# A change to a kernel

A Trainium2 kernel in raw Bass. Each change is traced through the code before it is run; then its result is given, and at the end why.

## The inputs

From the reference program:

~~~python
D_MODEL = 1024
BATCH = 1
SEQ = 512
DEPTH = 2
DEC_BATCH = 8
DEC_SEQ = 4
PAST_LEN = 256
PAGE_SIZE = 128
N_MIXERS = 2
CONV_EXPAND = 2
D_CONV = CONV_EXPAND * D_MODEL
CONV_WIDTH = 31
CONV_STATE = CONV_WIDTH - 1
N_HEADS = 16
HEAD_DIM = D_MODEL // N_HEADS
N_KV_GROUPS = 4
HEADS_PER_GROUP = N_HEADS // N_KV_GROUPS
D_ATTN = N_HEADS * HEAD_DIM
D_KV = N_KV_GROUPS * HEAD_DIM
CMP_BLOCK = 32
CMP_STRIDE = 16
CMP_HIDDEN = 2 * HEAD_DIM
SEL_BLOCK = 64
N_SELECT = 16
WINDOW = 512
N_BRANCH = 3
N_KV_SLOTS = 6
N_PAGED_SLOTS = 4
Q_BLOCK = 64
NSA_IN = 2 * D_ATTN + N_KV_SLOTS * D_KV + N_BRANCH * N_HEADS
N_CONV_LAYERS = (DEPTH + 1) // 2
N_NSA_LAYERS = DEPTH // 2
NORM_EPS = 1e-6
FORCE_SCORE = 1e4
kernel_name = "conformer_conv_nsa_hybrid_step"
_drawn_inputs = setup_inputs
def setup_inputs(seed: int = 0) -> dict:
    key = jax.random.key(seed)
    ks = jax.random.split(key, 24)
    nrm = lambda k, shape, sc: jax.random.normal(k, shape, jnp.float32) * sc
    n_pages = PAST_LEN // PAGE_SIZE
    n_used = DEC_BATCH * n_pages
    n_pool = (5 * n_used + 3) // 4
    perm = jax.random.permutation(ks[0], n_pool)
    page_table = perm[:n_used].reshape(DEC_BATCH, n_pages).astype(jnp.int32)
    win_keep = min(WINDOW, PAST_LEN)
    return {
        "x_prompt": nrm(ks[1], (BATCH, SEQ, D_MODEL), 1.0),
        "x_sample": nrm(ks[2], (DEC_BATCH, DEC_SEQ, D_MODEL), 1.0),
        "cache_kv": nrm(ks[3], (N_NSA_LAYERS, n_pool, PAGE_SIZE, N_PAGED_SLOTS, N_KV_GROUPS, HEAD_DIM), 1.0),
        "state_kv_win": nrm(ks[4], (N_NSA_LAYERS, DEC_BATCH, win_keep, 2, N_KV_GROUPS, HEAD_DIM), 1.0),
        "state_conv": nrm(ks[5], (N_CONV_LAYERS, DEC_BATCH, CONV_STATE, D_CONV), 0.5),
        "page_table": page_table,
        "norm_g": 1.0 + nrm(ks[6], (DEPTH, D_MODEL), 0.02),
        "final_norm_g": 1.0 + nrm(ks[7], (D_MODEL,), 0.02),
        "conv_w_in": nrm(ks[8], (N_CONV_LAYERS, D_MODEL, 3 * D_CONV), D_MODEL ** -0.5),
        "conv_dw_w": nrm(ks[9], (N_CONV_LAYERS, CONV_WIDTH, D_CONV), CONV_WIDTH ** -0.5),
        "conv_dw_b": nrm(ks[10], (N_CONV_LAYERS, D_CONV), 0.02),
        "conv_ln_g": 1.0 + nrm(ks[11], (N_CONV_LAYERS, D_CONV), 0.02),
        "conv_ln_b": nrm(ks[12], (N_CONV_LAYERS, D_CONV), 0.02),
        "conv_w_out": nrm(ks[13], (N_CONV_LAYERS, D_CONV, D_MODEL), D_CONV ** -0.5),
        "nsa_w_in": nrm(ks[14], (N_NSA_LAYERS, D_MODEL, NSA_IN), D_MODEL ** -0.5),
        "nsa_w_out": nrm(ks[15], (N_NSA_LAYERS, D_ATTN, D_MODEL), D_ATTN ** -0.5),
        "nsa_cmp_pe": nrm(ks[16], (N_NSA_LAYERS, 2, CMP_BLOCK, HEAD_DIM), 0.1),
        "nsa_cmp_w1": nrm(ks[17], (N_NSA_LAYERS, 2, CMP_BLOCK, HEAD_DIM, CMP_HIDDEN), (CMP_BLOCK * HEAD_DIM) ** -0.5),
        "nsa_cmp_w2": nrm(ks[18], (N_NSA_LAYERS, 2, CMP_HIDDEN, HEAD_DIM), CMP_HIDDEN ** -0.5),
    }
def setup_inputs(seed=0):
    import zlib
    import numpy as np
    out = dict(_drawn_inputs(seed))
    spreads = {}
    factors = {'final_norm_g': 2.865,
     'conv_dw_b': 3.995,
     'conv_ln_g': 7.023,
     'conv_ln_b': 8.0,
     'nsa_cmp_pe': 3.658}
    for name, (base, spread) in spreads.items():
        noise = np.random.default_rng([zlib.crc32(name.encode()), seed]).standard_normal(out[name].shape)
        drawn = base * np.exp(spread * noise) if base else spread * noise
        out[name] = jnp.asarray(drawn.astype(out[name].dtype))
    for name, factor in factors.items():
        out[name] = (out[name] * factor).astype(out[name].dtype)
    return out
~~~

## The kernel

This version passes the check below. Parts that the changes do not touch are left out, as marked.

~~~python
import numpy as np
import concourse.bass as bass
from concourse import mybir
from contextlib import ExitStack
F32 = mybir.dt.float32
F32R = mybir.dt.float32r
I32 = mybir.dt.int32
ACT = mybir.ActivationFunctionType
ALU = mybir.AluOpType
AX = mybir.AxisListType
P = 128
D = 1024
KT = D // P
NP_, NS_ = 512, 32
T = NP_ + NS_
TA = 256
TB = T - TA
Q = T // 4
SEQS, STEPS = 8, 4
DC = 2048
CT = DC // P
TAPS = 31
STATE = TAPS - 1
PTAPS = 4
PTAPS_LAST = 24
NSH = 4
NCG = 4
GW = NP_ + PTAPS_LAST - NSH
BTAPS = 6
MTAPS = 3
ATAPS = TAPS - PTAPS - BTAPS - MTAPS
ASTEPS = ATAPS - 1
BSTEPS = BTAPS + 2
# ... lines 34 to 40 left out
CSUB = CSTRIDE // 2
# ... lines 42 to 46 left out
VTOK = 2 * GROUPS * HD + GL
VH = VTOK // 2
FT_KV, FT_Q, FT_Z = 8, 8, 8
FT = FT_KV + FT_Q + FT_Z
NKEY = PAST + NS_
BASE = 16512
def kept_steps_to(c):
    return BSTEPS * c + 1 if isinstance(c, int) and c == CT - 1 else BSTEPS * (c + 1)
def reaches(i, n):
    return not isinstance(i, int) or i >= n
SAMPLE_WIN = 8
def unit(u):
    m = u // 4
    return u % 4 // 2, m // 2, 2 * (m % 2) + u % 2
def slope_of(i, r):
# ... lines 62 to 65 left out
def build(nc, io):
    ctx = ExitStack()
    with ctx:
        def at(name, shape, offset, dt=F32):
            return nc.alloc_sbuf_tensor_at(name, shape, dt, offset=offset)
        def sem(name):
            return ctx.enter_context(nc.semaphore(name))
        ROW = T * 4
        o = BASE
        X = at("X", [P, KT, T], o); o += KT * ROW
        SM = o; o += 12288
        HR = o; o += KT * ROW
        W1R = o; o += 16384
        G0 = o; o += 2 * KT * ROW
        G1 = o
        NR = 229344 - 4 * ROW
# ... lines 82 to 84 left out
        gains = at("gains", [P, 3, KT], s); s += 96
        lng = at("lng", [P, CT], s); s += 64
        lnb = at("lnb", [P, CT], s); s += 64
        SMT = s
        taps = at("taps", [P, CT, 32], s); s += CT * 128
# ... lines 90 to 97 stand in the diff
        ringAh = at("ringAh", [P, 3, KT, P], W1R, F32R)
        diag = at("diag", [P, 2, PTAPS // NSH, NCG, 32], W1R + 3 * KT * P * 4)
        diag_last = at("diag_last", [P, PTAPS_LAST // NSH, NCG, 32], W1R)
        C = at("C", [P, CT, T], G0)
        s = G1
        Z1 = at("Z1", [P, CT, T], s); s += CT * ROW
        ringA = at("ringA", [P, 2, 3, KT, P], s); RINGA = s
        ringAl = at("ringAl", [P, 2, 3, KT, P], s, F32R)
        s += 2 * 3 * KT * P * 4
        VS = at("VS", [P, CT, SEQS, STATE + STEPS], s); s += CT * SEQS * (STATE + STEPS) * 4
        VP = at("VP", [P, 2, STATE + NP_], s); s += 2 * 2176
        sig = at("sig", [P, 2, T], s); s += 2 * ROW
        acc = at("acc", [P, NP_], s); s += NP_ * 4
# ... lines 111 to 117 stand in the diff
        Ch = at("Ch", [P, CT, T], G1, F32R)
        Cl = at("Cl", [P, CT, T], G0, F32R)
# ... lines 120 to 126 stand in the diff
        s += 2 * NP_ * 4
        rowsel = at("rowsel", [NS_, 2, P], s)
        vcs = at("vcs", [P, GROUPS * HD], s); s += GROUPS * HD * 4
        assert s <= VSR + 17408
        s = VSR + 17408
# ... lines 132 to 137 left out
        KKm = at("KKm", [P, 2, CSUB, GROUPS * 32 + 2], NR)
        cmpm = at("cmpm", [P, CSUB, SEQS * GROUPS, 16], G0)
        S = at("S", [P, 4, NP_], s); s += 4 * NP_ * 4
        assert s <= NR - 2048
        cache_cmp = at("cache_cmp", [P, 2, SEQS * GROUPS, P], G1)
        cache_sel = at("cache_sel", [P, SEQS, NPG, 4 * P], G1)
        s = RINGA - 2048
        KTm = at("KTm", [P, 2, 2, T], s); s += 4 * ROW
# ... lines 146 to 170 left out
        PTA = at("PTA", [P, 2, 2, 2, 2, P], HR)
        PTB = at("PTB", [P, 2, 4, 2, P], HR + 8 * 2 * P * 4)
# ... lines 173 to 207 left out
        ps = ctx.enter_context(nc.psum_tensor("ps", [P, 8, 512], F32))
        def halves(i):
            return ((ps[:, 2 * i, 0:TA], slice(0, TA)), (ps[:, 2 * i + 1, 0:TB], slice(TA, T)))
        def prompt_of(i):
            return ps[:, 2 * i:2 * i + 2, 0:TA]
        def windows(ap, n):
            return bass.AP(ap.tensor, ap.offset, [list(ap.ap[0]), [1, NSH], [1, n]])
        def sample_of(i):
            return ps[:, 2 * i + 1, TA:TB]
# ... lines 217 to 222 left out
        g_in = sem("g_in")
        wA_in = [sem(f"wA_in{i}") for i in range(2)]
        wC_in = [sem(f"wC_in{i}") for i in range(3)]
# ... lines 226 to 228 left out
        squared = sem("squared")
        sq_summed = sem("sq_summed")
# ... lines 231 to 238 left out
        x_again = sem("x_again")
        wAh_ready = sem("wAh_ready")
        wAl_ready = sem("wAl_ready")
        diag_ready = sem("diag_ready")
        taps_done = sem("taps_done")
        ones_set = sem("ones_set")
        gate_done = sem("gate_done")
        lin_done = sem("lin_done")
        z_done = sem("z_done")
        sig_ready = sem("sig_ready")
        z_kept = sem("z_kept")
        tail_kept = sem("tail_kept")
        tap_set = sem("tap_set")
        v_ready = sem("v_ready")
        near_set = sem("near_set")
        near_step = sem("near_step")
        mid_set = sem("mid_set")
        mid_sum = sem("mid_sum")
        kept_step = sem("kept_step")
        pool_step = sem("pool_step")
# ... lines 259 to 266 left out
        wCh_ready = sem("wCh_ready")
# ... lines 268 to 373 left out
        def _(sp):
# ... lines 375 to 383 left out
            sp.dma_start(taps[:], io["taps"]).then_inc(wrep_in, 16)
            for j in range(NCG):
                src = io["taps"][32 * j:32 * j + 32]
                n = CT * 32 - NSH + 1
                sp.dma_start(wrep[:, j].rearrange("p t k -> p (t k)")[:, 0:n], windows(src, n)).then_inc(wrep_in, 16)
            src = io["ident"][0:32, 0:32]
            sp.dma_start(istack[:], bass.AP(src.tensor, src.offset, [list(src.ap[0]), [0, NSH], [1, 32]])).then_inc(wrep_in, 16)
# ... lines 391 to 395 left out
            def spread_taps(c, par, ptaps=PTAPS, strips=range(NCG)):
                sp.wait_ge(v_ready, 2 * c + 1)
                if reaches(c, 1):
                    sp.wait_ge(taps_done, c)
                k0, width = TAPS - ptaps, NP_ + ptaps - NSH
                for j in strips:
                    src = VP[32 * j:32 * j + 32, par, k0:k0 + width]
                    sp.dma_start(G[:, j, 0:width], windows(src, width)).then_inc(g_in, 16)
# ... lines 404 to 408 left out
                spread_taps(2 * j, 0)
                load_wA(2 * j + 2, 0, j)
                spread_taps(2 * j + 1, 1)
                load_wA(2 * j + 3, 1, j)
# ... lines 413 to 429 stand in the diff
            sp.wait_ge(pool_step, 7 * CT)
            for n in range(3):
                sp.dma_start(ringE[:, n], io["w_f"][n]).then_inc(wE_in[n], 16)
            sp.dma_start(wtok[:], io["w_t"]).then_inc(wtok_in, 16)
            sp.wait_ge(out1_done, KT)
            sp.wait_ge(pages_in, 16)
            def load_cache_cmp(i):
                page = sp.value_load(pages[0:1, i:i + 1], min_val=0, max_val=io["cache_cmp"].shape[0] - 1)
                q, pg = divmod(i, NPG)
                for kv in range(2):
                    sp.dma_start(cache_cmp[:, kv, q::SEQS, pg * SEL:(pg + 1) * SEL],
                                 io["cache_cmp"][bass.ds(page, 1), :, kv].rearrange("o p g t -> (o p) g t")).then_inc(cmp_in, 16)
            for n in range(3, FT):
# ... lines 443 to 449 left out
                if n == FT_KV + 3:
# ... lines 451 to 456 left out
                    sp.dma_start(io["v_new"][0:NS_, 4], V[0:NS_, 4, 0:2 * GROUPS * HD]).then_inc(stored, 16)
# ... lines 458 to 487 left out
        def _(pe):
            def add_up(bank, row, first, last, n=Q):
                for j in range(4):
                    mm = nc.tensor.matmul(ps[32 * j:32 * j + 32, bank, 0:n], ones[:, 0:32], row[:, n * j:n * j + n],
                                          start=first, stop=last)
                return mm
# ... lines 494 to 499 left out
            for k in range(KT):
                pe.wait_ge(squared, k + 1)
                add_up(7, sq[:, k % 2], k == 0, k == KT - 1).then_inc(sq_summed, 1)
            pe.wait_ge(rstd_kept, 1)
            for half in range(2):
                for b in range(2):
                    j = 2 * b + half
                    mm = nc.tensor.matmul(ps[:, 6 + b, Q * half:Q * half + Q], ones[32 * j:32 * j + 1, :],
                                          rstd4[32 * j:32 * j + 1, :], start=True, stop=True)
# ... lines 509 to 513 left out
            def split_product(dst_of, wh, wl, xh, xl, first, last):
                for w, x, begins, ends in ((wh, xh, first, False), (wh, xl, False, False), (wl, xh, False, last)):
                    for dst, cols in dst_of:
                        mm = nc.tensor.matmul(dst, w, x[:, cols], start=begins, stop=ends)
                return mm
            def project(c, par, j, pair, done):
                pe.wait_ge(wAl_ready, 3 * c + j + 1)
                for k in range(KT):
                    mm = split_product(halves(pair), ringAh[:, j, k, :], ringAl[:, par, j, k, :],
                                       Hh[:, k, :], Xl[:, k, :], k == 0, k == KT - 1)
                mm.then_inc(done, 1)
            def add_to_mean(c):
# ... lines 526 to 539 stand in the diff
                if reaches(c, 1):
                    pe.wait_ge(sig_ready, c)
                project(c, par, 0, 0, gate_done)
                if reaches(c, 1):
                    add_taps(c - 1, [diag[:, 1 - par, q] for q in range(PTAPS // NSH)])
                    pe.wait_ge(v_ready, 2 * c)
                project(c, par, 1, 1, lin_done)
                if reaches(c, 1):
                    pe.wait_ge(z_kept, c)
                project(c, par, 2, 2, z_done)
            def first_tile():
                for k in range(KT):
                    pe.wait_ge(h1h_ready, k + 1)
                    pe.wait_ge(h1l_ready, k + 1)
                    for j in range(2):
                        if k == 0:
                            pe.wait_ge(wAl_ready, j + 1)
                        mm = split_product(halves(j), ringAh[:, j, k, :], ringAl[:, 0, j, k, :],
                                           Hh[:, k, :], Xl[:, k, :], k == 0, k == KT - 1)
# ... lines 559 to 581 stand in the diff
                return split_product(halves(1 + (n + 1) % 3), ringCh[n % 3][:, k, :], ringCl[:, n % 3, k, :],
                                     Ch[:, k, :], Cl[:, k, :], k == 0, k == CT - 1)
            def sum_x(k):
                pe.wait_ge(squared, KT + CT + k + 1)
                add_up(0, sq[:, k % 2], k == 0, k == KT - 1).then_inc(sq_summed, 1)
            pe.wait_ge(wCh_ready, 2)
# ... lines 588 to 595 left out
            for n in range(2, KT):
                pe.wait_ge(wCh_ready, n + 1)
# ... lines 598 to 675 left out
            for kv in range(2):
# ... lines 677 to 679 left out
                for m in range(CSUB):
                    pe.wait_ge(cmpm_ready, CSUB * kv + m + 1)
                    for a in range(2):
                        w, first, last = W1[:, kv, CSUB * a + m, :], m == a == 0, m == CSUB - 1 and a == 1
# ... lines 684 to 779 left out
            def pv(i, m, half):
                gp, b, late = i // 4, m // 2, m % 2
                bank = 6 + i % 2
# ... lines 783 to 791 left out
                for k in range(2 * half, 2 * half + 2):
                    first = max(k, 2 * late)
                    for j in range(4):
                        v = b * GROUPS * HD + gp * P + 32 * j
                        src = (PTB[:, j // 2, k] if late else PTA[:, b, j // 2, k])[:, first % 2:2, :]
# ... lines 797 to 942 left out
            spread(2, rstd4).then_inc(rstd_ready, 1)
        @block.scalar
        def _(act):
            for k in range(KT):
                act.wait_ge(x_in[k // 2], 16)
                if k >= 2:
                    act.wait_ge(sq_summed, k - 1)
                nc.scalar.activation(sq[:, k % 2, :], X[:, k, :], ACT.Square).then_inc(squared, 1)
            act.wait_ge(ones_set, 3)
            def root(n, cols=Q):
                nc.scalar.activation(scrap[:, 0:1], one[:], ACT.Sqrt)
                act.wait_ge(inv_var, n)
                nc.scalar.activation(rstd4[:, 0:cols], rstd4[:, 0:cols], ACT.Sqrt).then_inc(rstd_kept, 1)
            root(1)
            def high_wA(par, j):
                nc.scalar.activation(ringAh[:, j], ringA[:, par, j], ACT.Copy).then_inc(wAh_ready, 1)
            act.wait_ge(wA_in[0], 16)
            for j in range(3):
                high_wA(0, j)
            for k in range(KT):
# ... lines 963 to 968 stand in the diff
                    act.wait_ge(v_ready, 2 * c - 2)
                nc.scalar.activation(sig[:, par, 0:NP_].rearrange("p (b t) -> p b t", b=2), prompt_of(0), ACT.Sigmoid)
                nc.scalar.activation(sig[:, par, NP_:T], sample_of(0), ACT.Sigmoid).then_inc(sig_ready, 1)
                if next_turn is not None:
                    act.wait_ge(wA_in[1 - par], 16 * next_turn)
                    high_wA(1 - par, 0)
# ... lines 975 to 980 stand in the diff
                    for j in range(2, NCG):
                        src = VP[32 * j:32 * j + 32, par, TAPS - PTAPS_LAST:TAPS - PTAPS_LAST + width]
                        act.dma_start(G[:, j, 0:width], windows(src, width)).then_inc(g_in, 16)
                act.wait_ge(v_ready, 2 * c + 2)
                act.wait_ge(tap_set, c + 1)
                if reaches(c, 1):
                    act.wait_ge(near_step, ASTEPS * c)
                nc.scalar.activation(ps[:, 7], VP[:, par, 0:NP_], ACT.Identity, scale=tapc[:, par, 0:1],
                                     bias=tapc[:, par, TAPS:TAPS + 1]).then_inc(near_set, 1)
                if next_turn is not None:
                    if reaches(c, 1):
                        act.wait_ge(mid_sum, 2 * c)
                        act.wait_ge(kept_step, BSTEPS * (c - 1) + 2)
                    for j in range(MTAPS):
                        tap = ATAPS + j
# ... lines 996 to 1005 stand in the diff
            with act.Fori(1, CT // 2 - 1) as j:
                tile(2 * j, 0, j + 1)
# ... lines 1008 to 1019 stand in the diff
                    act.wait_ge(sq_summed, KT + c - 3)
                nc.scalar.activation(sqc[:, c % 4, :], C[:, c, :], ACT.Square).then_inc(squared, 1)
            root(2)
            nc.scalar.activation(scrap[:, 1:2], one[:], ACT.Silu)
            def high_wC(n):
                if n == 3:
                    act.wait_ge(wCl_first, 3)
                if n >= 3:
                    act.wait_ge(out1_done, n - 2)
# ... lines 1029 to 1034 stand in the diff
                                         bias=lnb[:, c:c + 1]).then_inc(activated, 1)
                if c >= 2:
                    act.wait_ge(c_gated, c - 1)
                    nc.scalar.activation(Ch[:, c - 2, :], C[:, c - 2, :], ACT.Copy).then_inc(ch_ready, 1)
            def square_x(k):
                act.wait_ge(x_added, k + 1)
                act.wait_ge(sq_summed, KT + CT + k - 1)
                nc.scalar.activation(sq[:, k % 2, :], X[:, k, :], ACT.Square).then_inc(squared, 1)
            def high_wE(n):
# ... lines 1044 to 1048 left out
                nc.scalar.activation(ringEh[n % 2][:], ringE[:, n % 3], ACT.Copy).then_inc(wEh_ready, 1)
# ... lines 1050 to 1055 left out
            def high_h(k):
                nc.scalar.activation(Hh[:, k, :], X[:, k, :], ACT.Copy, scale=gains[:, 1, k:k + 1]).then_inc(hh_ready, 1)
# ... lines 1058 to 1077 left out
            for i in range(5):
                rows = slice(0, P) if i < 4 else slice(P - NS_, P)
                act.wait_ge(tok_done, i + 1)
                nc.scalar.activation(V[0:rows.stop - rows.start, i, :].rearrange("p (b n) -> p b n", b=2),
                                     ps[rows, tok_bank(i):tok_bank(i) + 2, 0:VH], ACT.Copy,
                                     scale=rcol[rows, i:i + 1]).then_inc(v_kept, 1)
# ... lines 1084 to 1171 left out
        def _(dve):
            nc.vector.memset(ones[:], 1.0).then_inc(ones_set, 1)
            nc.vector.memset(VP[:, :, 0:STATE], 0.0).then_inc(ones_set, 1)
            nc.vector.memset(one[:], 1.0).then_inc(ones_set, 1)
            def inverse_variance(n, bank, count, done, cols=Q):
                dve.wait_ge(sq_summed, done)
                nc.vector.tensor_scalar(rstd4[:, 0:cols], ps[:, bank, 0:cols], 1.0 / count, EPS,
                                        ALU.mult, ALU.add).then_inc(mean_sq, 1)
                dve.wait_ge(mean_sq, n)
                nc.vector.reciprocal(rstd4[:, 0:cols], rstd4[:, 0:cols]).then_inc(inv_var, 1)
            def normalized(dst, src, gain, factor):
                return nc.vector.scalar_tensor_tensor(quarters(dst), quarters(src), gain, factor, ALU.mult, ALU.mult)
            def low_h1(k):
                dve.wait_ge(h1h_ready, k + 1)
                nc.vector.tensor_tensor(Xl[:, k, :], X[:, k, :], Hh[:, k, :].bitcast(F32), ALU.subtract).then_inc(h1l_ready, 1)
# ... lines 1187 to 1189 left out
            for k in range(KT):
                x2 = X[:, k, :].rearrange("p (b t) -> p b t", b=2)
                nc.vector.scalar_tensor_tensor(x2, x2, gains[:, 0, k:k + 1], ps[:, 6:8, 0:2 * Q],
                                               ALU.mult, ALU.mult).then_inc(h_ready, 1)
                if k >= 1:
                    low_h1(k - 1)
            low_h1(KT - 1)
            dve.wait_ge(wrep_in, 16 * (NCG + 3))
            dve.wait_ge(ones_set, 2)
            def near_tap(c, par, k, last):
                src, w = VP[:, par, k:k + NP_], tapc[:, par, k:k + 1]
                if k == 1:
                    dve.wait_ge(near_set, c + 1)
                else:
                    dve.wait_ge(near_step, ASTEPS * c + k - 1)
                nc.vector.scalar_tensor_tensor(acc[:] if k == last else ps[:, 7], src, w, ps[:, 7],
                                               ALU.mult, ALU.add).then_inc(near_step, 1)
            def far_tap(c, par, j):
                k = ATAPS + MTAPS + j
                dst = C[:, c, 0:NP_] if j == BTAPS - 1 else ps[:, 6]
# ... lines 1210 to 1219 stand in the diff
                    dve.wait_ge(tail_kept, c - 1)
                nc.vector.tensor_tensor(VP[:, par, STATE:].rearrange("p (b t) -> p b t", b=2), prompt_of(1),
                                        sig[:, par, 0:NP_].rearrange("p (b t) -> p b t", b=2),
                                        ALU.mult).then_inc(v_ready, 1)
# ... lines 1224 to 1252 stand in the diff
            dve.wait_ge(pool_step, 7 * CT)
# ... lines 1254 to 1259 stand in the diff
            def scale(c):
                nc.vector.tensor_tensor(quarters(C[:, c, :]), quarters(C[:, c, :]), ps[:, 0:4, 0:Q],
                                        ALU.mult).then_inc(scaled, 1)
            for c in range(CT + 4):
                if c < CT:
                    scale(c)
                if c >= 4:
                    dve.wait_ge(ch_ready, c - 3)
                    nc.vector.tensor_tensor(Cl[:, c - 4, :], C[:, c - 4, :], Ch[:, c - 4, :].bitcast(F32),
                                            ALU.subtract).then_inc(cl_ready, 1)
            def low_wC(n):
                dve.wait_ge(wCh_ready, n + 1)
                nc.vector.tensor_tensor(ringCl[:, n % 3], ringC[:, n % 3], ringCh[n % 3][:].bitcast(F32),
                                        ALU.subtract).then_inc(wCl_ready, 1)
            for n in range(KT):
                if n + 3 < KT:
                    low_wC(n + 3)
                if n == 0:
                    dve.wait_ge(x_again, 16)
                dve.wait_ge(out1_done, n + 1)
                nc.vector.tensor_tensor(X[:, n, 0:NP_].rearrange("p (b t) -> p b t", b=2), prompt_of(1 + (n + 1) % 3),
                                        X[:, n, 0:NP_].rearrange("p (b t) -> p b t", b=2), ALU.add)
                nc.vector.tensor_tensor(X[:, n, NP_:T], sample_of(1 + (n + 1) % 3), X[:, n, NP_:T],
                                        ALU.add).then_inc(x_added, 1)
            dve.wait_ge(x_added, KT)
            def low_wE(n):
# ... lines 1286 to 1288 left out
                nc.vector.tensor_tensor(ringEl[:, n % 3], ringE[:, n % 3], ringEh[n % 2][:].bitcast(F32),
                                        ALU.subtract).then_inc(wEl_ready, 1)
# ... lines 1291 to 1526 left out
            def add_out(n):
# ... lines 1528 to 1530 left out
                else:
                    pair = (n - 4) % 3
                    nc.vector.tensor_tensor(split(X[:, n, 0:NP_]), prompt_of(pair), split(X[:, n, 0:NP_]), ALU.add)
                    nc.vector.tensor_tensor(X[:, n, NP_:T], sample_of(pair), X[:, n, NP_:T], ALU.add).then_inc(x2_added, 1)
            for v in range(2 * KT):
# ... lines 1536 to 1541 left out
                if 3 <= v < 15:
                    if v - 3 >= SAMPLE_WIN:
                        sample_keep(v - 3 - 4)
                    elif (v - 3) % 2:
# ... lines 1546 to 1553 left out
            nc.vector.tensor_tensor(X[:, 0:4, NP_:T], ps[:, 6, 0:4 * NS_].rearrange("p (k t) -> p k t", k=4),
                                    X[:, 0:4, NP_:T], ALU.add).then_inc(x2s_added, 1)
            add_out(KT - 1)
            inverse_variance(4, 7, D, 3 * KT + CT)
            dve.wait_ge(rstd_ready, 5)
            dve.wait_ge(x2_added, KT)
            for k in range(KT):
                normalized(X[:, k, :], X[:, k, :], gains[:, 2, k:k + 1], ps[:, 2:6, 0:Q]).then_inc(y_ready, 1)
        @block.gpsimd
        def _(pool):
            def tile(c, par):
                pool.wait_ge(v_ready, 2 * c + 2)
                pool.wait_ge(tap_set, c + 1)
                if reaches(c, 1):
                    pool.wait_ge(pool_step, 7 * c)
                for s0 in range(STEPS):
                    win = VS[:, c, :, s0:s0 + TAPS].rearrange("p s k -> p k s")
                    dst = prod[:, 0:TAPS, s0:NS_:STEPS]
                    w = tapc[:, par, 0:TAPS].unsqueeze(2).to_broadcast([P, TAPS, SEQS])
                    op = nc.gpsimd.tensor_tensor(dst, win, w, ALU.mult)
                op.then_inc(pool_step, 1)
                nc.gpsimd.tensor_tensor(prod[:, TAPS, :], ones[:, 0:NS_],
                                        tapc[:, par, TAPS:TAPS + 1].to_broadcast([P, NS_]), ALU.mult).then_inc(pool_step, 1)
                for i, n in enumerate((16, 8, 4, 2)):
                    pool.wait_ge(pool_step, 7 * c + 2 + i)
                    nc.gpsimd.tensor_tensor(prod[:, 0:n, :], prod[:, 0:n, :], prod[:, n:2 * n, :],
                                            ALU.add).then_inc(pool_step, 1)
                pool.wait_ge(pool_step, 7 * c + 6)
                nc.gpsimd.tensor_tensor(C[:, c, NP_:T], prod[:, 0, :], prod[:, 1, :], ALU.add).then_inc(pool_step, 1)
            pool.wait_ge(ones_set, 1)
            def diagonals(c, par, ptaps=PTAPS):
                if ptaps == PTAPS_LAST:
                    pool.wait_ge(gate_done, CT)
                elif reaches(c, 2):
                    pool.wait_ge(taps_done, c - 1)
                n = ptaps // NSH
                dst = diag[:, par] if ptaps == PTAPS else diag_last[:]
                w = wrep[:, :, c, TAPS - ptaps:TAPS:NSH].rearrange("p j q -> p q j").unsqueeze(3)
                nc.gpsimd.tensor_tensor(dst, istack[:].unsqueeze(1).unsqueeze(1).to_broadcast([P, n, NCG, 32]),
                                        w.to_broadcast([P, n, NCG, 32]), ALU.mult).then_inc(diag_ready, 1)
            def low_wA(c, par, j):
                pool.wait_ge(wAh_ready, 3 * c + j + 1)
                nc.gpsimd.tensor_tensor(ringAl[:, par, j], ringA[:, par, j], ringAh[:, j].bitcast(F32),
                                        ALU.subtract).then_inc(wAl_ready, 1)
            def middle(c):
                pool.wait_ge(mid_set, MTAPS * (c + 1))
                for j in range(1, MTAPS):
                    if j == 2:
                        pool.wait_ge(mid_sum, 2 * c + 1)
                    nc.gpsimd.tensor_tensor(mid[0][:], mid[0][:], mid[j][:], ALU.add).then_inc(mid_sum, 1)
            def tile_and_next(c, par):
                low_wA(c + 1, 1 - par, 0)
                low_wA(c + 1, 1 - par, 1)
# ... lines 1607 to 1613 stand in the diff
            low_wA(0, 0, 2)
            pool.wait_ge(wrep_in, 16 * (NCG + 3))
            tile_and_next(0, 0)
            tile_and_next(1, 1)
            with pool.Fori(1, CT // 2 - 1) as j:
                tile_and_next(2 * j, 0)
# ... lines 1620 to 1632 stand in the diff
                pool.wait_ge(activated, c + 1)
                nc.gpsimd.tensor_tensor(C[:, c, :], C[:, c, :], Z1[:, c, :], ALU.mult).then_inc(c_gated, 1)
            for n in range(2):
                pool.wait_ge(wEh_ready, n + 1)
                nc.gpsimd.tensor_tensor(ringEl[:, n], ringE[:, n], ringEh[n][:].bitcast(F32),
                                        ALU.subtract).then_inc(wEl_first, 1)
# ... lines 1639 to 1650 left out
            pool.wait_ge(kept_step, kept_steps_to(CT - 1))
# ... lines 1652 to 1659 left out
            for i, (r, half) in enumerate(((1, 1), (1, 0), (0, 1), (0, 0))):
                rows = slice(HD * r, HD * r + HD)
                nc.gpsimd.tensor_tensor(KL[r][HD * half:HD * half + HD, 0, :, 0:NP_], KTm[rows, 0, :, 0:NP_],
                                        KS[0][rows, r::2, :].bitcast(F32), ALU.subtract).then_inc(kl_ready, 1)
# ... lines 1664 to 1750 left out
def kernel(x_prompt, x_sample, cache_kv, state_kv_win, state_conv, page_table, norm_g, final_norm_g,
# ... lines 1752 to 1755 left out
    A = np.asarray
# ... lines 1757 to 1762 left out
    taps = np.concatenate([A(conv_dw_w)[0], A(conv_dw_b)], axis=0)
# ... lines 1764 to 1802 left out
    io = {}
    for n, a in arrays.items():
        io[n] = nc.dram_tensor(f"in_{n}", a.shape, mybir.dt.from_np(a.dtype), kind="ExternalInput").ap()
    for n, shape in outs.items():
        io[n] = nc.dram_tensor(f"out_{n}", shape, F32, kind="ExternalOutput").ap()
# ... lines 1808 to 1827 left out
~~~

## The check

Each version is built for the chip and then run in the instruction-level simulator with its race detector on. The run must end, and the outputs must be finite and agree with the reference within bounds. A version can fail by a data race, a semaphore race, a deadlock, NaN or inf, wrong values, a read of memory that it has not written, or a refusal by the build. The simulator fills memory that was never written with NaN and refuses most reads of bytes that still belong to an earlier tile.

## Change 1, to the kernel above

~~~diff
--- before.py
+++ after.py
@@ -90,8 +90,8 @@
         tapc = at("tapc", [P, 2, 32], s); s += 256
         ctail = at("ctail", [P, CT, STATE], s); s += CT * STATE * 4
         SMX = s
-        mean4 = at("mean4", [P, Q], NR)
-        rstd4 = at("rstd4", [P, Q], NR + ROW)
+        mean4 = at("mean4", [P, Q], NR + ROW + 32)
+        rstd4 = at("rstd4", [P, Q], NR + ROW + 32 + Q * 4)
         sq = at("sq", [P, 2, T], NR + 2 * ROW)
         Hh = at("Hh", [P, KT, T], HR, F32R)
         Xl = at("Xl", [P, KT, T], BASE, F32R)
@@ -111,7 +111,10 @@
         prod = at("prod", [P, 32, NS_], s); s += 32 * NS_ * 4
         mid = [at("mid0", [P, NP_], NR + 2 * ROW), at("mid1", [P, NP_], NR + 2 * ROW + NP_ * 4),
                at("mid2", [P, NP_], W1R + 3 * KT * P * 4 + NP_ * 4)]
+        zlast_h = at("zlast_h", [P, KT, P], s, F32R)
+        zlast_l = at("zlast_l", [P, KT, P], s + KT * P * 4, F32R)
         wrep = at("wrep", [P, NCG, CT, 32], s); s += NCG * CT * 32 * 4
+        WC2 = s
         istack = at("istack", [P, 32], s); s += 128
         G = at("G", [P, NCG, GW], s); s += NCG * GW * 4
         assert s <= 229344
@@ -120,7 +123,7 @@
         sqc = at("sqc", [P, 4, T], RINGA + 2 * 3 * KT * P * 4 + 17408)
         ringC = at("ringC", [P, 3, CT, P], RINGA)
         ringCl = at("ringCl", [P, 3, CT, P], RINGA, F32R)
-        ringCh = [at(f"ringCh{i}", [P, CT, P], o, F32R) for i, o in enumerate((HR, W1R, W1R + CT * P * 4))]
+        ringCh = [at(f"ringCh{i}", [P, CT, P], o, F32R) for i, o in enumerate((W1R + CT * P * 4, W1R, WC2))]
         s = VSR = RINGA + 2 * 3 * KT * P * 4
         ringE = at("ringE", [P, 3, KT, P], s); s += 3 * KT * P * 4
         BIAS = s
@@ -413,17 +416,23 @@
             spread_taps(CT - 2, 0)
             spread_taps(CT - 1, 1, PTAPS_LAST, range(0, 2))
             for n in range(KT):
-                if n < 3:
-                    sp.wait_ge(z_done, CT)
+                if n == 0:
+                    sp.wait_ge(lin_done, CT)
+                    sp.wait_ge(g_in, 16 * NCG * CT)
+                elif n == 1:
+                    sp.wait_ge(z_done, CT - 1)
+                elif n == 2:
+                    sp.wait_ge(wAl_ready, 3 * CT)
                 else:
                     sp.wait_ge(out1_done, n - 2)
                 sp.dma_start(ringC[:, n % 3], io["w_c"][n]).then_inc(wC_in[n % 3], 16)
                 if n == 2:
-                    sp.dma_start(X[:], io["x"]).then_inc(x_again, 16)
                     sp.wait_ge(tail_kept, CT)
                     sp.dma_start(io["conv_p"], ctail[:]).then_inc(store_p, 16)
                     sp.wait_ge(v_ready, 2 * CT)
                     sp.dma_start(io["conv_s"], VS[:]).then_inc(store_s, 16)
+                    sp.wait_ge(z_done, CT)
+                    sp.dma_start(X[:], io["x"]).then_inc(x_again, 16)
             for name, tile in (("slopes", slopes), ("dist", dist), ("pe", pe_in), ("w2", W2), ("headsel", headsel), ("rowsel", rowsel)):
                 sp.dma_start(tile[:], io[name]).then_inc(small_in, 16)
             sp.wait_ge(store_s, 16)
@@ -526,14 +535,14 @@
                 pe.wait_ge(kept_step, kept_steps_to(c))
                 pe.wait_ge(pool_step, 7 * c + 7)
                 add_up(0, C[:, c, :], c == 0, c == CT - 1).then_inc(c_summed, 1)
-            def add_taps(c, diags):
+            def add_taps(c, diags, bank=6):
                 pe.wait_ge(diag_ready, c + 1)
                 pe.wait_ge(g_in, 16 * NCG * (c + 1))
-                if reaches(c, 1):
+                if reaches(c, 1) and bank == 6:
                     pe.wait_ge(kept_step, BSTEPS * c)
                 for q, d in enumerate(diags):
                     for j in range(NCG):
-                        mm = nc.tensor.matmul(ps[32 * j:32 * j + 32, 6], d[:, j, :], G[:, j, NSH * q:NSH * q + NP_],
+                        mm = nc.tensor.matmul(ps[32 * j:32 * j + 32, bank], d[:, j, :], G[:, j, NSH * q:NSH * q + NP_],
                                               start=(q == 0), stop=(q == len(diags) - 1))
                 mm.then_inc(taps_done, 1)
             def tile(c, par):
@@ -559,23 +568,53 @@
                         if k == KT - 1:
                             mm.then_inc(gate_done if j == 0 else lin_done, 1)
                 project(0, 0, 2, 2, z_done)
+            def last_tiles():
+                a, b = CT - 2, CT - 1
+                pe.wait_ge(sig_ready, a)
+                project(a, 0, 0, 0, gate_done)
+                add_taps(a - 1, [diag[:, 1, q] for q in range(PTAPS // NSH)])
+                pe.wait_ge(v_ready, 2 * a)
+                project(a, 0, 1, 1, lin_done)
+                pe.wait_ge(sig_ready, b)
+                project(b, 1, 0, 0, gate_done)
+                pe.wait_ge(v_ready, 2 * b)
+                project(b, 1, 1, 1, lin_done)
+                add_taps(a, [diag[:, 0, q] for q in range(PTAPS // NSH)])
+                pe.wait_ge(z_kept, a)
+                project(a, 0, 2, 2, z_done)
+            def z_last(ks):
+                for k in ks:
+                    mm = split_product(halves(1), zlast_h[:, k, :], zlast_l[:, k, :], Hh[:, k, :], Xl[:, k, :],
+                                       k == 0, k == KT - 1)
+                return mm
+            def add_squares(cs):
+                for c in cs:
+                    pe.wait_ge(squared, KT + c + 1)
+                    add_up(0, sqc[:, c % 4], c == 0, c == CT - 1).then_inc(sq_summed, 1)
             first_tile()
-            for c in range(1, CT):
+            for c in range(1, CT - 2):
                 tile(c, c % 2)
+            last_tiles()
             pe.wait_ge(sig_ready, CT)
-            for c in range(9):
+            for c in range(6):
                 add_to_mean(c)
-            add_taps(CT - 1, [diag_last[:, q] for q in range(PTAPS_LAST // NSH)])
-            for c in range(9, CT):
+            add_taps(CT - 1, [diag_last[:, q] for q in range(PTAPS_LAST // NSH)], 1)
+            for c in range(6, CT):
                 add_to_mean(c)
-            pe.wait_ge(z_kept, CT)
+            pe.wait_ge(z_kept, CT - 1)
             pe.wait_ge(mean_ready, 1)
             spread(4, mean4).then_inc(mean_ready, 1)
-            pe.wait_ge(sig_ready, CT)
+            pe.wait_ge(wAl_ready, 3 * CT)
             pe.wait_ge(v_ready, 2 * CT)
-            for c in range(CT):
-                pe.wait_ge(squared, KT + c + 1)
-                add_up(0, sqc[:, c % 4], c == 0, c == CT - 1).then_inc(sq_summed, 1)
+            z_last(range(0, 2))
+            add_squares(range(0, 2))
+            z_last(range(2, 4))
+            add_squares(range(2, 5))
+            z_last(range(4, 6))
+            add_squares(range(5, 8))
+            z_last(range(6, KT)).then_inc(z_done, 1)
+            add_squares(range(8, CT))
+            pe.wait_ge(z_kept, CT)
             pe.wait_ge(rstd_kept, 2)
             spread(0, rstd4).then_inc(rstd_ready, 1)
             def out1(n, k):
@@ -963,6 +1002,10 @@
                 act.wait_ge(h_ready, k + 1)
                 nc.scalar.activation(Hh[:, k, :], X[:, k, :], ACT.Copy).then_inc(h1h_ready, 1)
             act.wait_ge(consts_in, 48)
+            def keep_z(c):
+                act.wait_ge(z_done, c + 1)
+                nc.scalar.activation(Z1[:, c, 0:NP_].rearrange("p (b t) -> p b t", b=2), prompt_of(2), ACT.Silu)
+                nc.scalar.activation(Z1[:, c, NP_:T], sample_of(2), ACT.Silu).then_inc(z_kept, 1)
             def tile(c, par, next_turn):
                 act.wait_ge(gate_done, c + 1)
                 if reaches(c, 2):
@@ -975,6 +1018,8 @@
                     act.wait_ge(lin_done, c + 1)
                     high_wA(1 - par, 1)
                 if next_turn is None:
+                    act.wait_ge(diag_ready, CT)
+                    nc.scalar.activation(zlast_h[:], ringA[:, 1, 2], ACT.Copy).then_inc(wAh_ready, 1)
                     act.wait_ge(v_ready, 2 * c + 1)
                     act.wait_ge(taps_done, c)
                     width = NP_ + PTAPS_LAST - NSH
@@ -996,10 +1041,8 @@
                         nc.scalar.activation(mid[j][:], VP[:, par, tap:tap + NP_], ACT.Copy,
                                              scale=tapc[:, par, tap:tap + 1]).then_inc(mid_set, 1)
                 nc.scalar.activation(ctail[:, c, :], VP[:, par, NP_:NP_ + STATE], ACT.Copy).then_inc(tail_kept, 1)
-                act.wait_ge(z_done, c + 1)
-                nc.scalar.activation(Z1[:, c, 0:NP_].rearrange("p (b t) -> p b t", b=2), prompt_of(2), ACT.Silu)
-                nc.scalar.activation(Z1[:, c, NP_:T], sample_of(2), ACT.Silu).then_inc(z_kept, 1)
-                if next_turn is not None:
+                if not (isinstance(c, int) and c >= CT - 2):
+                    keep_z(c)
                     high_wA(1 - par, 2)
             tile(0, 0, 1)
             tile(1, 1, 2)
@@ -1008,12 +1051,17 @@
                 tile(2 * j + 1, 1, j + 2)
             tile(CT - 2, 0, CT // 2)
             tile(CT - 1, 1, None)
-            for n in range(2):
+            keep_z(CT - 2)
+            for n in range(3):
                 act.wait_ge(wC_in[n], 16)
-                if n == 1:
+                if n == 0:
+                    act.wait_ge(taps_done, CT - 1)
+                    act.wait_ge(mid_sum, 2 * CT - 2)
+                    act.wait_ge(kept_step, BSTEPS * (CT - 2) + 2)
+                elif n == 1:
                     act.wait_ge(taps_done, CT)
                 nc.scalar.activation(ringCh[n][:], ringC[:, n], ACT.Copy).then_inc(wCh_ready, 1)
-            act.wait_ge(z_kept, CT)
+            act.wait_ge(z_kept, CT - 1)
             for c in range(CT):
                 act.wait_ge(centered, c + 1)
                 if c >= 4:
@@ -1029,6 +1077,9 @@
                 act.wait_ge(wC_in[n % 3], 16 * (n // 3 + 1))
                 nc.scalar.activation(ringCh[n % 3][:], ringC[:, n % 3], ACT.Copy).then_inc(wCh_ready, 1)
             for c in range(CT + 2):
+                if c == 4:
+                    act.wait_ge(z_kept, CT)
+                    nc.scalar.activation(Z1[:, CT - 1, :], Z1[:, CT - 1, :], ACT.Silu)
                 if c < CT:
                     act.wait_ge(scaled, c + 1)
                     nc.scalar.activation(C[:, c, :], C[:, c, :], ACT.Silu, scale=lng[:, c:c + 1],
@@ -1210,10 +1261,11 @@
                 dve.wait_ge(kept_step, BSTEPS * c + j + 2)
                 nc.vector.scalar_tensor_tensor(dst, VP[:, par, k:k + NP_], tapc[:, par, k:k + 1], ps[:, 6],
                                                ALU.mult, ALU.add).then_inc(kept_step, 1)
-            def tile(c, par, ntaps=ATAPS):
+            def set_taps(c, par):
                 if reaches(c, 2):
                     dve.wait_ge(pool_step, 7 * c - 7)
                 nc.vector.tensor_copy(tapc[:, par, :], taps[:, c, :]).then_inc(tap_set, 1)
+            def values(c, par):
                 dve.wait_ge(sig_ready, c + 1)
                 dve.wait_ge(lin_done, c + 1)
                 if reaches(c, 2):
@@ -1224,29 +1276,43 @@
                 nc.vector.tensor_tensor(VS[:, c, :, STATE:], sample_of(1).rearrange("p (s t) -> p s t", s=SEQS),
                                         sig[:, par, NP_:T].rearrange("p (s t) -> p s t", s=SEQS),
                                         ALU.mult).then_inc(v_ready, 1)
-                if reaches(c, 1):
-                    dve.wait_ge(near_step, ASTEPS * c)
-                    dve.wait_ge(taps_done, c)
-                    nc.vector.tensor_tensor(ps[:, 6], acc[:], ps[:, 6], ALU.add).then_inc(kept_step, 1)
-                    dve.wait_ge(kept_step, BSTEPS * (c - 1) + 1)
-                    dve.wait_ge(mid_sum, 2 * c)
-                    nc.vector.tensor_tensor(ps[:, 6], mid[0][:], ps[:, 6], ALU.add).then_inc(kept_step, 1)
+            def join(c):
+                dve.wait_ge(near_step, ASTEPS * c)
+                dve.wait_ge(taps_done, c)
+                nc.vector.tensor_tensor(ps[:, 6], acc[:], ps[:, 6], ALU.add).then_inc(kept_step, 1)
+                dve.wait_ge(kept_step, BSTEPS * (c - 1) + 1)
+                dve.wait_ge(mid_sum, 2 * c)
+                nc.vector.tensor_tensor(ps[:, 6], mid[0][:], ps[:, 6], ALU.add).then_inc(kept_step, 1)
+            def convolve(c, par, ks, last):
                 dve.wait_ge(tap_set, c + 1)
                 dve.wait_ge(v_ready, 2 * c + 1)
-                for k in range(1, ntaps):
-                    near_tap(c, par, k, ntaps - 1)
+                for k in ks:
+                    near_tap(c, par, k, last)
                     if k <= BTAPS and reaches(c, 1):
                         far_tap(c - 1, 1 - par, k - 1)
+            def tile(c, par):
+                set_taps(c, par)
+                values(c, par)
+                if reaches(c, 1):
+                    join(c)
+                convolve(c, par, range(1, ATAPS), ATAPS - 1)
             tile(0, 0)
             tile(1, 1)
             with dve.Fori(1, CT // 2 - 1) as j:
                 tile(2 * j, 0)
                 tile(2 * j + 1, 1)
-            tile(CT - 2, 0)
-            tile(CT - 1, 1, TAPS - PTAPS_LAST)
+            set_taps(CT - 2, 0)
+            values(CT - 2, 0)
+            join(CT - 2)
+            set_taps(CT - 1, 1)
+            convolve(CT - 2, 0, range(1, 10), ATAPS - 1)
+            values(CT - 1, 1)
+            convolve(CT - 2, 0, range(10, ATAPS), ATAPS - 1)
+            join(CT - 1)
+            convolve(CT - 1, 1, range(1, TAPS - PTAPS_LAST), TAPS - PTAPS_LAST - 1)
             dve.wait_ge(near_step, ASTEPS * (CT - 1) + TAPS - PTAPS_LAST - 1)
             dve.wait_ge(taps_done, CT)
-            nc.vector.tensor_tensor(C[:, CT - 1, 0:NP_], acc[:], ps[:, 6], ALU.add).then_inc(kept_step, 1)
+            nc.vector.tensor_tensor(C[:, CT - 1, 0:NP_], acc[:], ps[:, 1], ALU.add).then_inc(kept_step, 1)
             dve.wait_ge(c_summed, CT)
             nc.vector.tensor_scalar(mean4[:], ps[:, 0, 0:Q], 1.0 / DC, None, ALU.mult).then_inc(mean_ready, 1)
             dve.wait_ge(mean_ready, 2)
@@ -1254,6 +1320,9 @@
             for c in range(CT):
                 nc.vector.tensor_tensor(quarters(C[:, c, :]), quarters(C[:, c, :]), ps[:, 4:8, 0:Q],
                                         ALU.subtract).then_inc(centered, 1)
+            dve.wait_ge(z_done, CT)
+            nc.vector.tensor_copy(Z1[:, CT - 1, 0:NP_].rearrange("p (b t) -> p b t", b=2), prompt_of(1))
+            nc.vector.tensor_copy(Z1[:, CT - 1, NP_:T], sample_of(1)).then_inc(z_kept, 1)
             inverse_variance(2, 0, DC, KT + CT)
             dve.wait_ge(rstd_ready, 2)
             dve.wait_ge(squared, KT + CT)
@@ -1607,7 +1676,8 @@
                 diagonals(c, par)
                 tile(c, par)
                 middle(c)
-                low_wA(c + 1, 1 - par, 2)
+                if not (isinstance(c, int) and c == CT - 2):
+                    low_wA(c + 1, 1 - par, 2)
             low_wA(0, 0, 0)
             low_wA(0, 0, 1)
             pool.wait_ge(h1l_ready, KT - 2)
@@ -1620,13 +1690,11 @@
                 tile_and_next(2 * j + 1, 1)
             tile_and_next(CT - 2, 0)
             diagonals(CT - 1, 1, PTAPS_LAST)
+            pool.wait_ge(wAh_ready, 3 * CT)
+            nc.gpsimd.tensor_tensor(zlast_l[:], ringA[:, 1, 2], zlast_h[:].bitcast(F32), ALU.subtract).then_inc(wAl_ready, 1)
             tile(CT - 1, 1)
             for n in range(3):
-                pool.wait_ge(wCh_ready, min(n + 1, 2))
-                if n == 2:
-                    pool.wait_ge(wC_in[2], 16)
-                    nc.gpsimd.tensor_copy(ringCh[2][:], ringC[:, 2]).then_inc(wCh_ready, 1)
-                    pool.wait_ge(wCh_ready, 3)
+                pool.wait_ge(wCh_ready, n + 1)
                 nc.gpsimd.tensor_tensor(ringCl[:, n], ringC[:, n], ringCh[n][:].bitcast(F32),
                                         ALU.subtract).then_inc(wCl_first, 1)
             for c in range(CT):
~~~

### Trace

1. The hunks in order.
 - Layout: `mean4` and `rstd4` move to NR+2208 and NR+2752.
 - `zlast_h`/`zlast_l` are laid over `wrep`. `WC2` is named. `ringCh` slots become W1R+8192, W1R, WC2.
 - SP: `ringC` loads get separate gates. The reload of `X` moves after `z_done` CT.
 - PE: `add_taps` takes a bank. `last_tiles`, `z_last` and `add_squares` are added. The z projection of tile 15 goes to pair 1 (banks 2,3).
 - ACT: `keep_z` is split out, `zlast_h` is written, three `ringCh` copies are made, and a late Silu runs on `Z1[15]`.
 - DVE: `tile` is split into `set_taps`, `values`, `join`, `convolve`. The last two tiles are interleaved. `Z1[15]` is copied from banks 2,3.
 - Pool: writes `zlast_l` and no longer copies `ringCh[2]`.

2. Addresses. X starts at 16512, HR = 46208, W1R = 63616, G0 = 80000, G1 = 114816, RINGA = 149632, VS = 174208, VP = 191616, sig = 195968 (two slots of 2168 bytes with a 4352 step), acc = 200320, prod = 202368, wrep = 206464, WC2 = 214656, G = 214784 to 223296. The assert at 229344 holds, since `s` did not grow. `ringCh[2]` covers 214656 to 222848. `mean4` starts at NR+2208 = 222848, so it abuts without overlap. `rstd4` runs 223392 to 223936, past the end of G and below `sq` at 224992.

3. Is `wrep` still read when `zlast_h` lands? ACT runs `act.wait_ge(diag_ready, CT)`, and the sixteenth `diagonals` is the last reader of `wrep`. `zlast_l` follows `pool.wait_ge(wAh_ready, 3 * CT)`. Count of wAh_ready: 3 at the start, 3 per tile 0..13 gives 45, tile 14 gives 2, `zlast_h` makes 48. wAl_ready matches: 47 plus 1. This closes.

4. Ring loads. Slot 0 of `ringC` covers ringA (0,0),(0,1), slot 1 (0,2),(1,0), slot 2 (1,1),(1,2). Slot 0 waits `lin_done` 16, which follows gate and lin of tile 14 on PE. Slot 1 waits `z_done` 15, the z of tile 14. Slot 2 waits `wAl_ready` 48, after both zlast reads of ringA (1,2). PE starts and completes matmuls in program order, as the Trainium skill states in the TensorE page. This closes.

5. `ringCh[0]` covers 71808 to 80000: ringAh slice 2, diag and mid2. ACT first passes `keep_z(CT - 2)` (z_done 15), then `taps_done` 15 and `mid_sum` 30. `ringCh[1]` over `diag_last` and `ringCh[2]` over G follow `taps_done` 16. Could `wtok`, loaded by SP after out1_done 5, strike `ringCh[2]` while n = 5 uses it? Its `at` line is left out. If it lies in the run before `S`, then `assert s <= NR - 2048` after the 8192 bytes of `S` bounds it at 210400, below 214656. No conflict is shown.

6. PSUM on PE. `add_taps(15, ..., 1)` takes bank 1, last read by the sigmoid of tile 15, and `pe.wait_ge(sig_ready, CT)` precedes it. `z_last` takes banks 2,3 after `v_ready` 32. `spread(4, mean4)` takes banks 4 to 7 after `z_kept` 15. `spread(0, rstd4)` takes 0 to 3 after `z_kept` 16, which the DVE copy of `Z1[15]` raises. Bank 0 is reused for squares after `mean_ready`. This closes.

7. `Z1[15]`: the DVE copy raises z_kept to 16, and ACT at c == 4 waits for it and applies Silu in place. Pool reads it only after `activated` 16, raised by a later ACT instruction on a FIFO queue. `Ch[15]` comes after c_gated. This closes.

8. Is there a cycle among the waits in the last tiles? PE raises lin_done 16 after v_ready 30 and sig_ready 16. `values(15)` needs those, then PE runs `add_taps(14)` with kept_step 112. DVE reaches 112 at k = 6 of `convolve(14, range(1, 10))`, before `values(15)`. `join(15)` needs taps_done 15, which PE raises after `g_in` 960. No cycle.

9. DVE order at the end: `set_taps(14,0)`, `values(14,0)`, `join(14)`, `set_taps(CT - 1, 1)`, `convolve(CT - 2, 0, range(1, 10), ...)`, `values(15,1)`. `set_taps(15,1)` writes `tapc[:, 1, :]` from `taps[:, 15]`. Its wait is `pool_step` 98, which covers Pool's reads of the taps of tile 13. Who else still needs the taps of tile 13 in slot 1?

10. `convolve(14, 0, ...)` at k = 1..6 calls `far_tap(c - 1, 1 - par, k - 1)`, which is `far_tap(13, 1, 0..5)`. That reads `tapc[:, par, k:k + 1]` with par = 1 and k = 21..26. Before the change, `set_taps` of tile 15 ran only after all of tile 14, including these six far taps. Now slot 1 is overwritten just ahead of them. So the program order gives tile 13 six taps belonging to tile 15.

11. Is that write even ordered with those reads? The waits from the write to the first far tap are: `tap_set` 15, already met by tile 14's own set (the new write raises 16); `v_ready` 29; `near_set` 15, for which ACT waits only on tap_set 15; and `kept_step` 8·13+0+2 = 106, raised by `join(14)` before the write. None needs tap_set 16. The near tap between them carries no wait on it either.

12. The DVE is one queue, but the Trainium skill's VectorE page warns that a same-engine read after write, above all of a per-partition scalar operand, needs a semaphore; the pipeline drain is not a visibility fence. That page also says one intervening DVE op removed the stale read on silicon, and here `near_tap(14, k = 1)` intervenes, so the chip value may be the new one. The kernel itself waits even across intervening DVE ops: `tap_set` c+1 after two `values` ops and a join, and `kept_step` between chained adds. A detector that goes by semaphores would see the `tapc[:, 1]` write and the far tap's scalar read as unordered.

13. Other slot-1 readers of tile 13: ACT's Identity and its mid copies are covered by `mid_sum` 28 in `join(14)`, DVE's near taps by `near_step` 238 there, and Pool by pool_step 98. `VP[:, 1]` is overwritten by `values(15)` only after k = 9, whose wait on `near_step` proves those reads complete. Only `tapc` was moved too early.

14. Weighing: memory, counts and banks hold, while `set_taps(CT - 1, 1)` is certainly misplaced on every schedule. Even if the detector let the same-engine pair through, 128 channels of tile 13 would carry six wrong taps and spread through the layer norm and output, giving wrong values. The unordered write and read of `tapc[:, 1]` is met during the run, before any comparison. The forecast is a data race, with wrong values as the alternative.

Verdict before the run: it fails with a data race (chance of passing: 3 in 100).

### Result

The version failed with a data race.

~~~text
RaceCondition: Single-core race (core 0)
READ(tapc_56) without proper synchronization with prior op WRITE(tapc_56) which is DVE instruction #411, but this READ is only synchronized with DVE instructions through #410.
Prior Instruction I-9376 : DVE TensorCopy wait:S[pool_step]>=98 out=[dt.float32@tapc_56_set+32:[[64, 128], [1, 32]]] in=[dt.float32@taps_55_set+480:[[512, 128], [1, 32]]]  update:S[tap_set]++1
Current Instruction I-9382 : DVE TensorScalarPtr wait:S[kept_step]>=106 out=[dt.float32@ps_set+3072:[[4096, 128], [1, 512]]] in=[dt.float32@VP_71_set+563:[[1084, 128], [1, 512]], dt.float32@tapc_56_set+53:[[64, 128], [1, 1]], dt.float32@ps_set+3072:[[4096, 128], [1, 512]]] op0=AluOpType.mult reverse0=False op1=AluOpType.add reverse1=False apply_transpose=False is_tensor_scalar_addr=False is_scalar_tensor_tensor=True is_tensor_tensor_scan=False negate_second_output=False  update:S[kept_step]++1
~~~

## Trying a fix

Steps 9 to 12 found it: I-9376, waiting `pool_step` 98, is `set_taps(CT - 1, 1)`; I-9382, waiting `kept_step` 106, is `far_tap(13, 1, 0)`, reading offset 53 = 32 + 21. The repair must put that copy after tile 13's six far taps, before `values(CT - 1, 1)`.

~~~diff
--- before.py
+++ after.py
@@ -1305,6 +1305,6 @@
             values(CT - 2, 0)
             join(CT - 2)
+            convolve(CT - 2, 0, range(1, 10), ATAPS - 1)
             set_taps(CT - 1, 1)
-            convolve(CT - 2, 0, range(1, 10), ATAPS - 1)
             values(CT - 1, 1)
             convolve(CT - 2, 0, range(10, ATAPS), ATAPS - 1)
~~~

The far taps then read tile 13's own values, and the waits on `near_step` in taps 7 to 9 place those reads before the copy. Tile 15's readers still wait for `tap_set` 16, whose count is unchanged, and the copy's `pool_step` 98 depends on nothing later, so no cycle appears. The remaining risk is a second fault hidden behind the first, likely where moved `ringCh` slots meet left-out buffers. Chance of passing: 83 in 100.

The patched version passed the check.

The patched version passed, which confirms the cause; it was not run on a chip. The patch cures the fault: slot 1 of `tapc` now keeps tile 13's taps until its last far tap. It gives up only the early place of `set_taps(CT - 1, 1)`; `values(CT - 1, 1)` still runs between the two halves of tile 14. The forecast's second fault in left-out buffers, a guess, did not show. The try's word "must" is too strong for the place before `values(CT - 1, 1)`: every reader of tile 15's taps waits for `tap_set` 16, so a later place, after the six far taps and a wait that covers them and before DVE's own wait for `tap_set` 16, would serve too.

## Why change 1 failed

A buffer slot may be refilled only after the last reader of its old contents. Here the read after write on one engine was also unordered: the check wants a semaphore wait between the two, and the Trainium skill's VectorE page says that the drain alone does not make such a read safe. Before the change, tile 15's set followed all of tile 14, so slot 1 kept tile 13's taps through the far taps. A chip would be harmed too (not run): tile 13 would get tile 15's weights in its six far taps. A wait on `tap_set` 16 would only order this, not mend it.

The trace in hindsight. Steps 9 to 11 decided it, and their counts hold. Two side numbers are false. Step 2: "two slots of 2168 bytes with a 4352 step" for `sig`; it is [P, 2, T], 2176 bytes a slot and 4352 for both, 2168 being a `VP` slot. Step 8: "after v_ready 30 and sig_ready 16"; PE waits `sig_ready, b` with b = 15. Neither touches the finding. Step 2 also leaves out that `mean4`, from 222848, overlaps the tail of G, which ends at 223296; DVE writes `mean4` only after `taps_done` CT, so that is safe. Step 5's `wtok` bound rests on a left-out line and a guess. The doubt in steps 12 and 14, whether the detector accepts a same-engine pair, is settled: it does not accept this one. Wrong values were named as the alternative; the patched version does not have that fault.

To carry over. When a stage of a software pipeline is hoisted, list every later reader of the slot it overwrites, including reads made on behalf of an earlier tile such as `far_tap(c - 1, 1 - par, ...)`, before checking its semaphores.
